# A change to a kernel

A Trainium2 kernel in raw Bass. Each change is traced through the code before it is run; then its result is given, and at the end why.

## The inputs

From the reference program:

~~~python
D_MODEL = 1024
BATCH = 1
SEQ = 1024
DEPTH = 1
DEC_BATCH = 8
DEC_SEQ = 4
PAST_LEN = 256
PAGE_SIZE = 128
H_A = 4
DK_A = 128
DV_A = 128
CONV_A = 4
DELTA_CHUNK = 64
QKV_A = 2 * H_A * DK_A + H_A * DV_A
H_B = 4
DH_B = 64
DV_B = 2 * DH_B
Q_BLOCK = 128
NUM_BUCKETS = 32
MAX_DISTANCE = 128
NEG_INF = -1e30
BRANCH_W = H_A * DV_A
D_FF = 2816
CONV_F = 3
EPS = 1e-6
SPLIT_SIZES = (QKV_A, H_A * DV_A, H_A, H_A, H_B * 2 * DH_B, H_B * 2 * DH_B, H_B * DV_B, D_MODEL, D_MODEL)
N_IN = QKV_A + H_A * DV_A + 2 * H_A + 2 * H_B * 2 * DH_B + H_B * DV_B + 2 * D_MODEL
kernel_name = 'hybrid_gdn_diffattn_convffn_step'
~~~

The reference program's inputs, by name, type and shape:

~~~text
x_prompt: float32 [1, 1024, 1024]
x_sample: float32 [8, 4, 1024]
cache_k: float32 [1, 20, 128, 4, 128]
cache_v: float32 [1, 20, 128, 4, 128]
state_delta: float32 [1, 8, 4, 128, 128]
state_conv_a: float32 [1, 8, 3, 1536]
state_conv_ffn: float32 [1, 8, 2, 5632]
page_table: int32 [8, 2]
rel_bias: float32 [32, 4]
norm_mix: float32 [1, 1024]
w_in: float32 [1, 1024, 5640]
conv_a: float32 [1, 4, 1536]
a_log: float32 [1, 4]
dt_bias: float32 [1, 4]
onorm_a: float32 [1, 128]
qnorm_b: float32 [1, 64]
knorm_b: float32 [1, 64]
lam_q1: float32 [1, 64]
lam_k1: float32 [1, 64]
lam_q2: float32 [1, 64]
lam_k2: float32 [1, 64]
subln_b: float32 [1, 128]
w_branch: float32 [1, 2, 512, 1024]
w_o: float32 [1, 1024, 1024]
norm_ffn: float32 [1, 1024]
w_up: float32 [1, 1024, 5632]
conv_f: float32 [1, 3, 5632]
conv_f_b: float32 [1, 5632]
w_down: float32 [1, 2816, 1024]
~~~

## The kernel

This version passes the check below. Parts that the changes do not touch are left out, as marked.

~~~python
import math
from contextlib import ExitStack
import numpy as np
import concourse.bass as bass
from concourse import mybir
F32 = mybir.dt.float32
F32R = mybir.dt.float32r
I32 = mybir.dt.int32
ALU = mybir.AluOpType
ACT = mybir.ActivationFunctionType
AX = mybir.AxisListType
P = 128
D = 1024
KC = D // P
SEQ = 1024
NSEQ, QN = 8, 4
NS = NSEQ * QN
T = SEQ + NS
TPAD = SEQ + 128
PT = SEQ // P
NB, BW = 3, T // 3
H = 4
DH = 128
W = H * DH
QKV = 3 * W
CA = QKV // P
# ... lines 27 to 36 left out
C_BA = QKV + W
C_Q = C_BA + 2 * H
C_K, C_V = C_Q + W, C_Q + 2 * W
C_GA = C_Q + 3 * W
C_GB = C_GA + D
LEVELS = 7
# ... lines 43 to 85 left out
class Links:
    def __init__(self, eng, sem, base=0):
        self.eng, self.sem, self.base, self.n = eng, sem, base, 0
# ... lines 89 to 107 left out
    for _ in range(3):
# ... lines 109 to 115 left out
M_END = 212800
ROW = T * 4
M_CONST = 0
M_SMALL = 11776
M_H = 12800
M_QKV = M_H + 2 * KC * TPAD * 4
M_Z = M_QKV + 2 * H * ROW + (PT + 1) * W * 4
M_OA = M_Z + H * ROW
M_OB = M_OA + 2 * H * ROW
M_BIAS = M_END - 5536
M_MIX = M_H
M_U = M_MIX + 2 * KC * ROW
# ... lines 128 to 130 left out
class Core:
    def __init__(self, nc, dram):
        self.nc, self.d, self.sems = nc, dram, []
    def put(self, name, shape, offset, dt=F32):
        return self.nc.alloc_sbuf_tensor_at(name, shape, dt, offset=SBUF + offset)
    def area(self, pre, offset, end):
        at = [offset]
        def sb(name, shape, dt=F32):
            t = self.put(f"{pre}_{name}", shape, at[0], dt)
            at[0] += -(-int(np.prod(shape[1:])) * 4 // 32) * 32
            assert at[0] <= end, (pre, name, at[0], end)
            return t
        return sb
    def ps(self, ctx, name, banks=1):
        shape = [P, 512] if banks == 1 else [P, banks, 512]
        return ctx.enter_context(self.nc.psum_tensor(name, shape, F32))
    def sem(self, name):
        self.sems.append(self.nc.alloc_semaphore(name=name))
        return self.sems[-1]
    def clear(self):
        self.nc.clear_and_free_semaphores(self.sems)
        self.sems = []
        self.nc.all_engine_barrier()
    def c(self, name, n=P):
        a, b = CONST_AT[name]
# ... lines 156 to 162 stand in the diff
            sem(n) for n in ("const_in", "small_in", "bias_rows_out", "bias_in"))
        table_ready, rows_done, rows_sb, steps, lam_e, b16_done, b16_sb = (
# ... lines 165 to 174 left out
        scratch = nc.dram_tensor("bias_rows", (H, P, ML), F32, kind="Internal").ap()
        block = ctx.enter_context(nc.Block())
# ... lines 177 to 182 stand in the diff
            for n, name in enumerate(("lam_q1", "lam_k1", "lam_q2", "lam_k2")):
                act.dma_start(lams[:, n, :], d[name].partition_broadcast(P).rearrange("p a n -> p (a n)")).then_inc(small_in, 16)
            for buf, name in ((k.qw, "qnorm_b"), (k.kw, "knorm_b"), (k.alog, "a_log"), (k.dtb, "dt_bias")):
                act.dma_start(buf[:, :], d[name].partition_broadcast(P).rearrange("p a n -> p (a n)")).then_inc(small_in, 16)
            with nc.allow_non_contiguous_dma(reason="a few columns"):
                act.dma_start(k.wmix[:, :], d["norm_mix"].rearrange("a (c p) -> p (a c)", p=P)).then_inc(small_in, 16)
# ... lines 189 to 192 left out
            act.wait_ge(steps, 4)
# ... lines 194 to 212 left out
        def _(dve):
            link = Links(dve, steps)
            link(dve.memset(rel[BUCKETS:BUCKETS + 1, :], NEG))
            dve.wait_ge(small_in, 16 * 13)
            link(dve.tensor_tensor(prod[:, :, :], lams[:, 0:4:2, :], lams[:, 1:4:2, :], ALU.mult))
            link(dve.tensor_reduce(dots[:, :], prod[:, :, :], AX.X, ALU.add))
            link(dve.tensor_copy(relb[:, :, :], over(rel[:, :], P)))
            dve.wait_ge(lam_e, 1)
            link(dve.scalar_tensor_tensor(k.lam[:, :], dots[:, 1:2], -1.0, dots[:, 0:1], ALU.mult, ALU.add))
            link(dve.tensor_scalar(k.lam[:, :], k.lam[:, :], LAM0, None, ALU.add))
            link(dve.tensor_scalar(k.subln[:, :], k.subln[:, :], 1.0 - LAM0, None, ALU.mult))
        @block.tensor
        def _(pe):
            pe.wait_ge(const_in, 16)
            pe.wait_ge(steps, 4)
            for h in range(H):
                pe.matmul(prow[h][:, 0:ML], relb[:, h, :], k.c("hot", BUCKETS + 1), start=True, stop=True).then_inc(rows_done, 1)
            pe.wait_ge(bias_in, 16 * 2 * H)
            pe.matmul(p16[:, 0:PAST + QN], k.c("spread", 4 * QN), b16[:, :], start=True, stop=True).then_inc(b16_done, 1)
# ... lines 232 to 236 left out
    if n > 1:
        body(n - 1, False, True)
# ... lines 239 to 251 stand in the diff
        sp.dma_start(self.raw[u][:, 0:src.shape[1], :], src).then_inc(self.raw_in[u], 16)
    def high(self, act, u, i, kc, first):
        act.wait_ge(self.raw_in[u], 16 * i + 16)
        if not first:
            act.wait_ge(self.used[u], i)
        act.activation(self.hi[u][:, 0:kc, :], self.raw[u][:, 0:kc, :], ACT.Copy).then_inc(self.hi_ready[u], 1)
    def low(self, dve, u, i, kc):
# ... lines 259 to 269 stand in the diff
    pe.matmul(out, w[0], a[0], start=start, stop=False)
    pe.matmul(out, w[0], a[1], start=False, stop=False)
    ins = pe.matmul(out, w[1], a[0], start=False, stop=stop)
    if stop and done is not None:
        ins.then_inc(done, 1)
def turn_stage(k):
# ... lines 276 to 306 stand in the diff
                n = n_of(t)
                eng.wait_ge(turned, t + 1)
                if t:
                    eng.wait_ge(stored, 2 * t)
                copy(k.xT[:, 4 * half:4 * half + 4, t * P:t * P + n], hd(pt[:, 2 * (t % 2) + half, :])[:, :, 0:n]).then_inc(stored, 1)
        @block.scalar
        def _(act):
            store(act, lambda o, i: act.activation(o, i, ACT.Copy), 0)
        @block.vector
        def _(dve):
            store(dve, lambda o, i: dve.tensor_copy(o, i), 1)
def norm_stage(k, pre, xT, weight, hH, hL, sb, pad):
    nc = k.nc
    with ExitStack() as ctx:
        sem = lambda n: k.sem(f"{pre}_{n}")
        squared, summed, steps, rooted, scaled, high, low, low_pool, padded = (
            sem(n) for n in ("squared", "summed", "steps", "rooted", "scaled", "high", "low", "low_pool", "padded"))
        sq = sb("sq", [P, 2, T])
        rb = sb("rb", [P, T])
# ... lines 326 to 331 stand in the diff
                if c >= 2:
                    act.wait_ge(summed, c - 1)
                act.activation(sq[:, c % 2, :], xT[:, c, :], ACT.Square).then_inc(squared, 1)
            act.wait_ge(steps, 1)
            act.activation(rb[:, :], rb[:, :], ACT.Sqrt).then_inc(rooted, 1)
            for c in range(KC):
                act.wait_ge(scaled, c + 1)
                act.activation(hH[:, c, 0:T], sq[:, c % 2, :], ACT.Copy).then_inc(high, 1)
        @block.tensor
        def _(pe):
            for c in range(KC):
                pe.wait_ge(squared, c + 1)
                for b in range(NB):
                    ins = pe.matmul(ps[:, b, 0:BW], k.c("ones"), sq[:, c % 2, b * BW:(b + 1) * BW], start=(c == 0), stop=(c == KC - 1))
                ins.then_inc(summed, 1)
        @block.gpsimd
        def _(pool):
            if pad:
                for buf in (hH, hL):
                    pool.memset(buf[:, :, T:TPAD].bitcast(F32), 0.0).then_inc(padded, 1)
            for c in range(1, KC, 2):
                pool.wait_ge(high, c + 1)
                pool.tensor_tensor(hL[:, c, 0:T], sq[:, 1, :], hH[:, c, 0:T].bitcast(F32), ALU.subtract).then_inc(low_pool, 1)
        @block.vector
        def _(dve):
# ... lines 357 to 361 left out
            def lower(c):
                dve.wait_ge(high, c + 1)
                dve.tensor_tensor(hL[:, c, 0:T], sq[:, 0, :], hH[:, c, 0:T].bitcast(F32), ALU.subtract).then_inc(low, 1)
            for c in range(KC):
                if c >= 2:
                    dve.wait_ge(*((low_pool, c // 2) if c % 2 else (low, c // 2)))
                dve.scalar_tensor_tensor(sq[:, c % 2, :], xT[:, c, :], weight[:, c:c + 1], rb[:, :], ALU.mult, ALU.mult).then_inc(scaled, 1)
                if c % 2:
                    lower(c - 1)
def conv_proj_stage(k):
    nc, d = k.nc, k.d
    R = TA - 1
    RAW = R + SEQ + NSEQ * (R + QN)
# ... lines 375 to 377 left out
    with ExitStack() as ctx:
        sem = lambda n: k.sem(f"cv_{n}")
        proj_done = [sem(f"proj{u}") for u in range(2)]
        evac_done = [sem(f"evac{u}") for u in range(2)]
# ... lines 382 to 384 left out
        saved, taps_in, taps_turned, taps_sb, zeroed, last_turned, last_sb, last_out, chain, pool_held = (
            sem(n) for n in ("saved", "taps_in", "taps_turned", "taps_sb", "zeroed", "last_turned", "last_sb", "last_out", "chain", "pool_held"))
        sb = k.area("cv", M_OA, M_BIAS)
        w = Stream(k, "cv", sb, proj_done)
        raw = [sb(f"conv_in{u}", [P, RAW]) for u in range(2)]
        acc = [sb(f"acc{u}", [P, RAW]) for u in range(2)]
        nat = sb("nat", [NH + TA, QKV])
        taps = sb("taps", [P, CA, NH + TA])
        last = sb("last", [P, CA, LAST])
        ps = [k.ps(ctx, f"cv_ps{u}", 3) for u in range(2)]
        pt = k.ps(ctx, "cv_pt", 2)
        samp = [raw[u][:, R + SEQ:RAW].rearrange("p (s c) -> p s c", s=NSEQ) for u in range(2)]
        samp_out = [acc[u][:, R + SEQ:RAW].rearrange("p (s c) -> p s c", s=NSEQ) for u in range(2)]
        w_cols = d["w_in"].rearrange("a (c p) n -> p (a c) n", p=P)
        rows = k.qkvT_dram.rearrange("c p n -> p c n")
        NPAIR = (CA + H) // 2
        CPAIR = CA // 2
        block = ctx.enter_context(nc.Block())
        @block.sync
        def _(sp):
# ... lines 405 to 408 left out
            def step(i, first, last_step):
                for u in range(2):
                    if not last_step:
                        w.load(sp, u, i + 1, w_cols[:, :, at((2 * i + 2 + u) * P, P)], False)
# ... lines 413 to 419 left out
            def both(i, first):
                step(i, first, False)
# ... lines 422 to 427 stand in the diff
            sp.dma_start(d["conv_a_prompt"].rearrange("a b r n -> (a b r) n"), nat[0:R, :]).then_inc(last_out, 16)
# ... lines 429 to 431 left out
        def _(pe):
            pe.wait_ge(taps_in, 32)
            for c in range(CA):
                if c >= 2:
                    pe.wait_ge(taps_sb, c - 1)
                pe.transpose(pt[:, c % 2, 0:NH + TA], nat[:, c * P:(c + 1) * P], k.c("ident", NH + TA)[:, 0:NH + TA]).then_inc(taps_turned, 1)
            def chunks(i, first):
                for u in range(2):
                    if not first:
                        pe.wait_ge(evac_done[u], i)
# ... lines 442 to 451 left out
        def _(act):
            for u in range(2):
                w.high(act, u, 0, KC, True)
            def conv(i, first, final):
                for u in range(2):
                    act.wait_ge(proj_done[u], i + 1)
# ... lines 458 to 461 left out
                    for b in range(NB):
                        lo, hi = b * BW, min(SEQ, (b + 1) * BW)
# ... lines 464 to 480 left out
        def _(pool):
            def save(i, first):
                for u in range(2):
                    hold(pool, evac_done[u], i + 1, pool_held)
                    c = 2 * i + u
                    pool.tensor_copy(flat(last[:, at(c), 0:R]), raw[u][:, SEQ:SEQ + R]).then_inc(saved, 1)
                    pool.tensor_copy(last[:, at(c), R:LAST].rearrange("p a (s c) -> p (a s) c", s=NSEQ),
                                     samp[u][:, :, QN:QN + R]).then_inc(saved, 1)
            loop(pool, CPAIR, save)
        @block.vector
        def _(dve):
# ... lines 492 to 494 left out
            for c in range(CA):
                dve.wait_ge(taps_turned, c + 1)
                dve.tensor_copy(taps[:, c, :], pt[:, c % 2, 0:NH + TA]).then_inc(taps_sb, 1)
            dve.wait_ge(taps_sb, CA)
            dve.wait_ge(zeroed, 2)
            def conv(i, first):
                link = Links(dve, chain, 2 * (TA + 1) * i)
                for u in range(2):
                    c = 2 * i + u
                    w.low(dve, u, i + 1, KC)
                    dve.wait_ge(evac_done[u], i + 1)
# ... lines 506 to 516 left out
            for g in range(CA // 4):
                dve.wait_ge(last_turned, g + 1)
                dve.tensor_copy(nat[0:LAST, g * W:(g + 1) * W], pt[0:LAST, g % 2, :]).then_inc(last_sb, 1)
def gate_proj_stage(k):
    nc, d = k.nc, k.d
    with ExitStack() as ctx:
        sem = lambda n: k.sem(f"gp_{n}")
        proj_done = [sem(f"proj{u}") for u in range(2)]
# ... lines 525 to 531 stand in the diff
        rows = k.gate_dram.rearrange("c p n -> p c n")
# ... lines 533 to 540 stand in the diff
                        w.load(sp, u, i + 1, w_cols[:, :, at(i * P + (C_GA + u * D + P), P)], False)
                for u in range(2):
                    hold(sp, evac_done[u], i + 1, w.sp_held)
# ... lines 544 to 548 left out
        def _(pe):
            def step(i, first):
                for u in range(2):
                    if not first:
                        pe.wait_ge(evac_done[u], i)
                    w.multiply(pe, u, i, ps[u], k.hH, k.hL, KC)
            loop(pe, KC, step)
        @block.scalar
        def _(act):
            for u in range(2):
                w.high(act, u, 0, KC, True)
            def step(i, first, final):
                for u in range(2):
                    act.wait_ge(proj_done[u], i + 1)
# ... lines 563 to 568 left out
                    ins.then_inc(evac_done[u], 1)
            loop3(act, KC, step)
        @block.vector
        def _(dve):
            for u in range(2):
                w.low(dve, u, 0, KC)
            def step(i):
                for u in range(2):
                    w.low(dve, u, i, KC)
            with dve.Fori(1, KC) as i:
                step(i)
def gates_stage(k):
# ... lines 581 to 589 stand in the diff
        th, aa, mod = (sb(s, [P, PT + 1, H]) for s in ("th", "aa", "mod"))
# ... lines 591 to 599 stand in the diff
            for t in range(PT + 1):
                cols = slice(t * P, t * P + P)
                for c in range(KC):
                    three(pe, psv[:, t, :], (k.hH[:, c, cols], k.hL[:, c, cols]), (wH[:, c, :], wL[:, c, :]), c == 0, c == KC - 1,
                          proj_done if t == PT else None)
        @block.scalar
        def _(act):
            act.wait_ge(steps, 1)
            act.activation(th[:, :, :], ba[:, :, 0:H], ACT.Tanh, scale=0.5).then_inc(acts, 1)
            act.activation(k.alog[:, :], k.alog[:, :], ACT.Exp).then_inc(acts, 1)
            act.wait_ge(steps, 4)
            act.activation(mod[:, :, :], mod[:, :, :], ACT.Exp, scale=-1.0).then_inc(acts, 1)
            act.wait_ge(acts, 3)
            act.activation(mod[:, :, :], mod[:, :, :], ACT.Ln, bias=1.0).then_inc(acts, 1)
        @block.vector
        def _(dve):
            link = Links(dve, steps)
            dve.wait_ge(w_loaded, 16)
            dve.tensor_copy(wH[:, :, :], wb[:, :, :]).then_inc(split, 1)
            dve.wait_ge(split, 1)
            dve.tensor_tensor(wL[:, :, :], wb[:, :, :], wH[:, :, :].bitcast(F32), ALU.subtract).then_inc(split, 1)
            dve.wait_ge(proj_done, 1)
# ... lines 622 to 625 left out
            dve.wait_ge(acts, 4)
# ... lines 627 to 630 left out
def delta_stage(k, sample):
    nc, d = k.nc, k.d
    pre = "ds" if sample else "dp"
    n = NS if sample else P
    levels = SLEVELS if sample else LEVELS
    steps = 1 if sample else PT
    HN = H * n
    tri, neglow = ("s_triu", "s_neglow") if sample else ("triu", "neglow")
    tot = "s_same" if sample else "ones"
    with ExitStack() as ctx:
        sem = lambda s: k.sem(f"{pre}_{s}")
# ... lines 642 to 649 left out
        sb = k.area(pre, M_H, M_QKV)
# ... lines 651 to 654 left out
        gp = sb("gp", [n, HN])
# ... lines 656 to 676 left out
        ident = k.c("ident")
        block = ctx.enter_context(nc.Block())
# ... lines 679 to 993 left out
def qkv_stage(k):
    nc, d = k.nc, k.d
# ... lines 996 to 1007 stand in the diff
        ss, r, work = (sb(s, [P, G]) for s in ("ss", "r", "work"))
        nrm = sb("nrm", [P, 2, W])
        ps = [k.ps(ctx, f"qk_ps{u}") for u in range(4)]
        pt = [k.ps(ctx, f"qk_pt{u}") for u in range(2)]
        w_cols = d["w_in"].rearrange("a (c p) n -> p (a c) n", p=P)
# ... lines 1013 to 1016 left out
        block = ctx.enter_context(nc.Block())
        NT = PT + 1
# ... lines 1019 to 1027 stand in the diff
                src = nrm[0:n_of(t), (NT + t) % 2, :]
                sp.dma_start(kp[t * P:t * P + P, :] if t < PT else ks, src).then_inc(k_out[(NT + t) % 2], 16)
            sp.wait_ge(copied, 3 * NT)
            sp.dma_start(vp.rearrange("(t p) n -> p t n", p=P), k.v[:, 0:PT, :]).then_inc(v_out, 16)
            sp.dma_start(vs, k.v[0:NS, PT, :]).then_inc(v_out, 16)
# ... lines 1033 to 1036 left out
        def _(pe):
            def turn(j):
                n = n_of(j % NT)
                pe.wait_ge(normed, j + 1)
                if j >= 2:
                    pe.wait_ge(stored, j - 1)
                for h in range(H):
                    ins = pe.transpose(pt[j % 2][:, h * P:h * P + n], nrm[0:n, j % 2, h * P:h * P + P], k.c("ident", n)[:, 0:n])
                ins.then_inc(turned, 1)
            for g in range(3):
                for t in range(NT):
# ... lines 1048 to 1052 left out
                    for c in range(KC):
                        if t == 0:
                            pe.wait_ge(w_low, KC * g + c + 1)
# ... lines 1056 to 1084 left out
        def _(dve):
# ... lines 1086 to 1096 left out
            for j in range(2 * NT):
# ... lines 1098 to 1106 left out
                if j >= 2:
                    dve.wait_ge(turned, j - 1)
# ... lines 1109 to 1116 left out
def attention_steps():
    steps = [("idle",)]
    for i in range(PT):
        steps.append(("scores", i, 0))
        if i:
            steps.append(("turn", i - 1, 0))
        steps.append(("scores", i, 1))
        if i > 4:
            steps.append(("turn", i - 1, 1))
        if i:
            steps.append(("values", i - 1))
    steps += [("turn", PT - 1, 0), ("turn", PT - 1, 1), ("values", PT - 1), ("idle",), ("norm",), ("out", 0), ("out", 1), ("store",)]
    return steps
# ... lines 1130 to 1136 stand in the diff
    GROUPS = [(i, g) for i in range(PT) for g in range(0, i + 1, 4)]
    NG = len(GROUPS)
    first_group = [GROUPS.index((i, 0)) for i in range(PT)]
    ngroups = [(i + 4) // 4 for i in range(PT)]
    with ExitStack() as ctx:
        sem = lambda s: k.sem(f"dp_{s}")
        (staged, stage_in, gb_staged, identity_set, raw_turned, sums_done, gp_ready, gc_done, gc_read, row_done, negd_ready, exps_done,
         masks_done, qk_scaled, kv_scaled, qk_turned, qkT_ready, qg_ready, kk_done, m_ready, a_ready, x_done,
         xs_ready, zu_done, zl_done, level_done, w_done, w_ready, v_done, v_ready, o_done, su_done, s_ready,
         osum_done, o_scaled, o_turned, out_ready, chain, pchain, achain, state_out, held, pool_held) = (sem(s) for s in (
             "staged", "stage_in", "gb_staged", "identity_set", "raw_turned", "sums", "gp", "gc", "gc_read", "row", "negd", "exps",
# ... lines 1148 to 1155 left out
        sb = k.area("dp", M_H, M_QKV)
        stage = sb("stage", [P, CA, P])
        gb = sb("gb", [P, 2 * H])
        gp = sb("gp", [P, HN])
# ... lines 1160 to 1176 left out
        sb = k.area("at", M_OB, M_BIAS)
# ... lines 1178 to 1180 left out
        ps = k.ps(ctx, "at_ps", 2)[:, :, :].rearrange("p a n -> p (a n)")
        pt, po = (k.ps(ctx, s) for s in ("at_pt", "at_po"))
        ident = k.c("ident")
        block = ctx.enter_context(nc.Block())
# ... lines 1185 to 1187 left out
        def halves(eng, tile, beside, begin=None):
            def body(h, first):
                if begin:
# ... lines 1191 to 1199 stand in the diff
            return at(t * P, P)
        @block.sync
        def _(sp):
            rows = k.qkvT_dram.rearrange("c p n -> p c n")
            def stage_load(t, first, side):
                if not first:
                    hold(sp, raw_turned, t, staged)
                sp.dma_start(stage[:, :, :], rows[:, :, cols(t)]).then_inc(stage_in, 16)
            halves(sp, stage_load, None)
            sp.wait_ge(s_ready, PT)
            sp.dma_start(d["delta_prompt"].rearrange("a b h p n -> p (a b h) n"), S[:, :, :]).then_inc(state_out, 16)
            sp.wait_ge(state_out, 16)
        @block.gpsimd
        def _(pool):
            def tile(t, first, side):
# ... lines 1215 to 1221 left out
                for buf in (U, L):
                    pool.tensor_copy(hd(buf[:, :]), repeat(ident, H)).then_inc(identity_set, 1)
# ... lines 1224 to 1244 left out
        def _(pe):
            def beside(h, first, q):
# ... lines 1247 to 1297 left out
            def tile(t, first, side):
                LV = LEVELS
# ... lines 1300 to 1313 left out
                pe.matmul(B[3][:, 0:HN], k.c("ones"), gp[:, :], start=True, stop=True).then_inc(row_done, 1)
                side(1)
                pe.wait_ge(qk_scaled, t + 1)
                for b, nat in enumerate((qn, kn)):
                    for h in range(H):
                        ins = pe.transpose(B[b][:, h * P:h * P + P], nat[:, h * P:h * P + P], ident)
# ... lines 1320 to 1327 left out
                side(3)
                pe.wait_ge(m_ready, t + 1)
# ... lines 1330 to 1336 stand in the diff
                        s = slice(h * P, h * P + P)
                        ins = pe.matmul(B[2][:, s], m[:, s], U[:, s] if l else ident, start=True, stop=True)
# ... lines 1339 to 1344 stand in the diff
                            ins = pe.matmul(B[0][:, s], L[:, s], xs[:, s], start=True, stop=True)
                        ins.then_inc(zu_done, 1)
                        if l < LV - 1:
# ... lines 1348 to 1352 left out
                pe.wait_ge(level_done, (2 * LV - 1) * (t + 1))
# ... lines 1354 to 1388 left out
        def _(act):
            def beside(h, first, q):
# ... lines 1391 to 1417 left out
            def tile(t, first, side):
                LV = LEVELS
# ... lines 1420 to 1468 left out
        def _(dve):
# ... lines 1470 to 1474 left out
            def beside(h, first, q):
# ... lines 1476 to 1519 left out
            def tile(t, first, side):
                LV = LEVELS
# ... lines 1522 to 1594 left out
def decode_stage(k):
# ... lines 1596 to 1598 left out
    with ExitStack() as ctx:
        sem = lambda s: k.sem(f"de_{s}")
# ... lines 1601 to 1606 left out
        sb = k.area("de", M_H, M_QKV)
# ... lines 1608 to 1627 left out
        block = ctx.enter_context(nc.Block())
# ... lines 1629 to 1633 left out
        def _(sp):
            sp.dma_start(table[:, :], d["page_table"].rearrange("(a s) g -> a (s g)", a=1)).then_inc(table_in, 16)
            sp.dma_start(ob[:, :, :], k.ob_dram.rearrange("h p n -> p h n")).then_inc(ob_in, 16)
            sp.wait_ge(table_in, 16)
            for j in range(NPG):
                page = sp.value_load(table[0:1, j:j + 1], min_val=0, max_val=pool_pages - 1)
                if j >= 4:
                    sp.wait_ge(k_turned, j - 3)
                sp.dma_start(kpg[:, j % 4, :], ck[:, at(page), :].rearrange("p a n -> p (a n)")).then_inc(k_in[j % 4], 16)
                sp.dma_start(vpg[:, j, :], cv[:, at(page), :].rearrange("p a n -> p (a n)")).then_inc(v_in, 16)
        @block.tensor
        def _(pe):
            ident = k.c("ident")
# ... lines 1647 to 1694 left out
        def _(act):
            for j in range(NPG):
                act.wait_ge(k_turned, j + 1)
                if j >= 2:
                    act.wait_ge(scored, j - 1)
                act.activation(kpT[:, j % 2, :], pk[j % 2][:, :], ACT.Copy).then_inc(k_moved, 1)
            act.wait_ge(biased, 1)
            for r in range(RG):
                act.activation(X[:, r, :], X[:, r, :], ACT.Exp, bias=nmx[:, r:r + 1], scale=0.125,
                               accum_out=sums[:, r:r + 1]).then_inc(exped, 1)
# ... lines 1705 to 1752 left out
def mix_stage(k):
    nc, d = k.nc, k.d
    with ExitStack() as ctx:
        sem = lambda s: k.sem(f"mx_{s}")
        proj_done = [sem(f"proj{u}") for u in range(2)]
# ... lines 1758 to 1760 left out
        sb = k.area("mx", M_U, M_Z)
# ... lines 1762 to 1764 left out
        ps = [k.ps(ctx, f"mx_ps{u}", 3) for u in range(2)]
        b_cols = d["w_branch"].rearrange("a b (c p) n -> p (a b) c n", p=P)
        gates = k.gate_dram.rearrange("c p n -> p c n")
        block = ctx.enter_context(nc.Block())
        act_in = ((k.oaH, k.oaL), (k.obH, k.obL))
        @block.sync
        def _(sp):
            for u in range(2):
                w.load(sp, u, 0, b_cols[:, u, :, 0:P], True)
            def step(i, first, final):
                for u in range(2):
                    if not first:
                        hold(sp, gated[u], i, w.sp_held)
                    sp.dma_start(sg[u][:, :], flat(gates[:, at(i + u * KC), :])).then_inc(gate_in[u], 16)
                if not final:
                    for u in range(2):
                        w.load(sp, u, i + 1, b_cols[:, u, :, at(i * P + P, P)], False)
            loop3(sp, KC, step)
        @block.tensor
        def _(pe):
            def step(i, first):
                for u in range(2):
                    if not first:
                        pe.wait_ge(gated[u], i)
                    w.multiply(pe, u, i, ps[u], *act_in[u], H)
            loop(pe, KC, step)
        @block.scalar
        def _(act):
            for u in range(2):
                w.high(act, u, 0, H, True)
            def step(i, first, final):
                if not final:
                    for u in range(2):
                        w.high(act, u, i + 1, H, False)
                act.wait_ge(added, i + 1)
                act.activation(flat(k.mH[:, at(i), :]), mixed[0][:, :], ACT.Copy).then_inc(high, 1)
            loop3(act, KC, step)
# ... lines 1802 to 1823 left out
def out_proj_stage(k):
    nc, d = k.nc, k.d
    with ExitStack() as ctx:
        sem = lambda s: k.sem(f"wo_{s}")
        proj_done = [sem(f"proj{u}") for u in range(2)]
        added = [sem(f"added{u}") for u in range(2)]
        x_in = sem("x_in")
        w = Stream(k, "wo", k.area("wo", M_FFN, M_END), proj_done)
        ps = [k.ps(ctx, f"wo_ps{u}", 3) for u in range(2)]
        w_cols = d["w_o"].rearrange("a (c p) n -> p (a c) n", p=P)
        block = ctx.enter_context(nc.Block())
        NP = KC // 2
        @block.sync
        def _(sp):
            for u in range(2):
                w.load(sp, u, 0, w_cols[:, :, u * P:u * P + P], True)
            sp.dma_start(k.x1T[:, :, :], k.xT_dram.rearrange("c p n -> p c n")).then_inc(x_in, 16)
            with sp.Fori(1, NP) as i:
                for u in range(2):
                    w.load(sp, u, i, w_cols[:, :, at((2 * i + u) * P, P)], False)
        @block.tensor
        def _(pe):
            def step(i, first):
                for u in range(2):
                    if not first:
                        pe.wait_ge(added[u], i)
                    w.multiply(pe, u, i, ps[u], k.mH, k.mL, KC)
            loop(pe, NP, step)
        @block.scalar
        def _(act):
            def step(i, first):
                for u in range(2):
                    w.high(act, u, i, KC, first)
            loop(act, NP, step)
# ... lines 1858 to 1870 left out
def ffn_stage(k):
    nc, d = k.nc, k.d
    R = TF - 1
    RAW = R + SEQ + NSEQ * (R + QN)
# ... lines 1875 to 1879 left out
    ND = KC // 2
    with ExitStack() as ctx:
        sem = lambda n: k.sem(f"ff_{n}")
        proj_done = [sem(f"proj{u}") for u in range(2)]
        evac_done = [sem(f"evac{u}") for u in range(2)]
# ... lines 1885 to 1887 left out
        saved, taps_turned, taps_sb, last_turned, last_sb, zeroed, chain, silu_done, made, high, u_done, pool_held, dve_held = (
            sem(n) for n in ("saved", "taps_turned", "taps_sb", "last_turned", "last_sb", "zeroed", "chain", "silu", "made", "high",
                             "u", "pool_held", "dve_held"))
        UMAX = max(UPART)
        uH, uL = (k.put(f"ff_u{s}", [P, UMAX, T], M_U + i * UMAX * ROW, F32R) for i, s in enumerate("HL"))
        sb = k.area("ff", M_FFN, M_END)
        w = Stream(k, "ff", sb, proj_done)
        raw = [sb(f"conv_in{u}", [P, RAW]) for u in range(2)]
        acc = [sb(f"acc{u}", [P, RAW]) for u in range(2)]
        last = sb("last", [P, NC, LAST])
        sb = k.area("ff", M_CONST + 1024, M_SMALL)
        nat = sb("nat", [NR, 2, 4 * P])
        taps = sb("taps", [P, NC, NR])
        ps = [k.ps(ctx, f"ff_ps{u}", 3) for u in range(2)]
        pt = k.ps(ctx, "ff_pt", 2)
# ... lines 1903 to 1909 left out
        block = ctx.enter_context(nc.Block())
        parts, c0, i0 = [], 0, 0
        for n in UPART:
            parts.append((c0, n, i0))
            c0, i0 = c0 + n, i0 + n + ND
        pairs = i0
        def rest(eng, part, up, body):
            c, n, i = part
            steps, base = (n, i) if up else (ND, i + n)
# ... lines 1919 to 1959 left out
        def _(pe):
            for q in range(NQ):
# ... lines 1962 to 1964 left out
                for c in range(4):
                    ins = pe.transpose(pt[:, q % 2, c * P:c * P + NR], nat[:, q % 2, c * P:(c + 1) * P], k.c("ident", NR)[:, 0:NR])
                ins.then_inc(taps_turned, 1)
            for part in parts:
                c0, n, i0 = part
                def up(j, i, first, final):
                    for u in range(2):
                        if not first:
# ... lines 1973 to 1983 stand in the diff
                    pe.wait_ge(saved, 4 * CF)
                if q >= 2:
                    pe.wait_ge(last_sb, q - 1)
                for c in range(4):
                    ins = pe.transpose(pt[0:LAST, q % 2, c * P:c * P + P], last[:, 4 * q + c, :], k.c("ident"))
                ins.then_inc(last_turned, 1)
        @block.scalar
        def _(act):
            for u in range(2):
                w.high(act, u, 0, KC, True)
            for part in parts:
                c0, n, i0 = part
                def up(j, i, first, final):
                    for u in range(2):
                        act.wait_ge(proj_done[u], i + 1)
                        w.high(act, u, i + 1, kc_next(part, True, final), False)
                        if not first:
                            act.wait_ge(conv_done[u], j + c0)
                            act.wait_ge(saved, (j + c0) * 4 - 2 + 2 * u)
                        for b in range(NB):
                            lo, hi = b * BW, min(SEQ, (b + 1) * BW)
                            act.activation(raw[u][:, R + lo:R + hi], ps[u][:, b, 0:hi - lo], ACT.Copy)
                        act.activation(samp[u][:, :, R:R + QN], ps[u][:, NB - 1, BW - NS:BW].rearrange("p (s c) -> p s c", s=NSEQ),
                                       ACT.Copy).then_inc(evac_done[u], 1)
                    act.wait_ge(conv_done[0], j + (c0 + 1))
                    act.activation(acc[0][:, 0:OUT], acc[0][:, 0:OUT], ACT.Silu).then_inc(silu_done, 1)
                    act.wait_ge(made, j + (c0 + 1))
# ... lines 2011 to 2021 left out
        def _(pool):
            for part in parts:
                c0, n, i0 = part
                def save(j, i, first, final):
                    for u in range(2):
                        hold(pool, evac_done[u], i + 1, pool_held)
                        c = j + (c0 + u * CF)
                        pool.tensor_copy(flat(last[:, at(c), 0:R]), raw[u][:, SEQ:SEQ + R]).then_inc(saved, 1)
                        pool.tensor_copy(last[:, at(c), R:LAST].rearrange("p a (s c) -> p (a s) c", s=NSEQ),
                                         samp[u][:, :, QN:QN + R]).then_inc(saved, 1)
                rest(pool, part, True, save)
        @block.vector
        def _(dve):
# ... lines 2035 to 2045 left out
            for part in parts:
                c0, n, i0 = part
                def up(j, i, first, final):
# ... lines 2049 to 2067 left out
                    low = lambda o, a, b: dve.tensor_tensor(o, a, b.bitcast(F32), ALU.subtract).then_inc(u_done, 2)
# ... lines 2069 to 2086 left out
def out_stage(k):
    nc, d = k.nc, k.d
    with ExitStack() as ctx:
        turned, copied = k.sem("y_turned"), k.sem("y_copied")
        y_out = [k.sem(f"y_out{u}") for u in range(2)]
        y = k.put("y", [P, 2, D], M_U)
        pt = k.ps(ctx, "y_pt", 4)
        block = ctx.enter_context(nc.Block())
        n_of = lambda t: P if t < PT else NS
        @block.sync
        def _(sp):
            for t in range(PT + 1):
                sp.wait_ge(copied, 2 * (t + 1))
                dst = d["y_prompt"][0, t * P:t * P + P, :] if t < PT else d["y_sample"].rearrange("b q n -> (b q) n")
                sp.dma_start(dst, y[0:n_of(t), t % 2, :]).then_inc(y_out[t % 2], 16)
            for u in range(2):
                sp.wait_ge(y_out[u], 16 * ((PT + 2 - u) // 2))
        @block.tensor
        def _(pe):
            for t in range(PT + 1):
                n = n_of(t)
                if t >= 2:
                    pe.wait_ge(copied, 2 * (t - 1))
                for c in range(KC):
                    ins = pe.transpose(pt[0:n, 2 * (t % 2) + c // 4, c % 4 * P:c % 4 * P + P], k.x1T[:, c, t * P:t * P + n], k.c("ident"))
                ins.then_inc(turned, 1)
        def copy_out(eng, copy, half):
            for t in range(PT + 1):
                n = n_of(t)
                eng.wait_ge(turned, t + 1)
# ... lines 2117 to 2120 left out
                copy(y[0:n, t % 2, half * 512:(half + 1) * 512], pt[0:n, 2 * (t % 2) + half, :]).then_inc(copied, 1)
        @block.scalar
        def _(act):
            copy_out(act, lambda o, i: act.activation(o, i, ACT.Copy), 0)
        @block.vector
        def _(dve):
            copy_out(dve, lambda o, i: dve.tensor_copy(o, i), 1)
def layer(nc, d):
    k = Core(nc, d)
    k.const = k.put("const", [P, CONSTS.shape[1]], M_CONST)
    sb = k.area("small", M_SMALL, M_H)
# ... lines 2132 to 2137 stand in the diff
    k.sbias = k.put("sbias", [P, PAST + QN], M_BIAS + 4096)
# ... lines 2139 to 2156 stand in the diff
    mixers_stage(k)
    k.clear()
    delta_stage(k, True)
    k.clear()
    k.obH, k.obL = k.put("obH", [P, H, T], M_OB, F32R), k.put("obL", [P, H, T], M_Z, F32R)
    decode_stage(k)
    k.clear()
    k.mH, k.mL = (k.put(n, [P, KC, T], M_MIX + i * KC * ROW, F32R) for i, n in enumerate(("mH", "mL")))
    mix_stage(k)
    k.x1T = k.put("x1T", [P, KC, T], M_X1)
# ... lines 2167 to 2194 left out
~~~

## The check

Each version is built for the chip and then run in the instruction-level simulator with its race detector on. The run must end, and the outputs must be finite and agree with the reference within bounds. A version can fail by a data race, a semaphore race, a deadlock, NaN or inf, wrong values, a read of memory that it has not written, or a refusal by the build. The simulator fills memory that was never written with NaN and refuses most reads of bytes that still belong to an earlier tile.

## Change 1, to the kernel above

~~~diff
--- before.py
+++ after.py
@@ -156,7 +156,7 @@
         return self.const[0:n, a:b]
 def load_stage(k):
     nc, d = k.nc, k.d
-    sb = k.area("ld", M_H, M_BIAS)
+    sb = k.area("ld", M_H, M_QKV)
     with ExitStack() as ctx:
         sem = lambda n: k.sem(n)
         const_in, small_in, bias_rows_out, bias_in = (
@@ -177,6 +177,13 @@
         @block.sync
         def _(sp):
             sp.dma_start(k.const[:, :], d["consts"]).then_inc(const_in, 16)
+            xp = d["x_prompt"].rearrange("a (t p) n -> p (a t) n", p=P)
+            for u in range(PT // 2):
+                sp.dma_start(k.x[:, 2 * u:2 * u + 2, :], xp[:, 2 * u:2 * u + 2, :]).then_inc(k.x_in[u], 16)
+            sp.dma_start(k.x[0:NS, PT, :], d["x_sample"].rearrange("b q n -> (b q) n")).then_inc(k.x_in[PT // 2], 16)
+            w_cols = d["w_in"].rearrange("a (c p) n -> p (a c) n", p=P)
+            sp.dma_start(k.wq[:, :, :], w_cols[:, :, C_Q:C_Q + W]).then_inc(k.wq_in, 16)
+            sp.dma_start(k.wba[:, :, :], w_cols[:, :, C_BA:C_BA + 2 * H]).then_inc(k.wba_in, 16)
         @block.scalar
         def _(act):
             act.dma_start(rel[0:BUCKETS, :], d["rel_bias"]).then_inc(small_in, 16)
@@ -239,13 +246,15 @@
 def flat(ap):
     return ap.rearrange("p a n -> p (a n)")
 class Stream:
-    def __init__(self, k, pre, sb, used):
+    def __init__(self, k, pre, sb, used, begun=None):
         self.raw, self.hi, self.lo = ([sb(f"{s}{u}", [P, KC, P], dt) for u in range(2)]
                                       for s, dt in (("raw", F32), ("hi", F32R), ("lo", F32R)))
         self.raw_in, self.hi_ready, self.lo_ready = ([k.sem(f"{pre}_{s}{u}") for u in range(2)]
                                                      for s in ("raw_in", "hi_ready", "lo_ready"))
         self.sp_held = k.sem(f"{pre}_sp_held")
         self.used = used
+        if begun:
+            self.raw_in = begun
     def load(self, sp, u, i, src, first):
         if not first:
             hold(sp, self.lo_ready[u], i, self.sp_held)
@@ -259,11 +268,11 @@
         dve.wait_ge(self.hi_ready[u], i + 1)
         dve.tensor_tensor(self.lo[u][:, 0:kc, :], self.raw[u][:, 0:kc, :], self.hi[u][:, 0:kc, :].bitcast(F32),
                           ALU.subtract).then_inc(self.lo_ready[u], 1)
-    def multiply(self, pe, u, i, ps, actH, actL, kc):
+    def multiply(self, pe, u, i, ps, actH, actL, kc, part=None):
         pe.wait_ge(self.lo_ready[u], i + 1)
         for b in range(NB):
             cols = slice(b * BW, (b + 1) * BW)
-            for c in range(kc):
+            for c in part or range(kc):
                 three(pe, ps[:, b, 0:BW], (self.hi[u][:, c, :], self.lo[u][:, c, :]), (actH[:, c, cols], actL[:, c, cols]),
                       c == 0, c == kc - 1, self.used[u] if b == NB - 1 else None)
 def three(pe, out, w, a, start, stop, done=None):
@@ -276,31 +285,23 @@
     nc, d = k.nc, k.d
     with ExitStack() as ctx:
         sem = lambda n: k.sem(f"tx_{n}")
-        x_in = [sem(f"x_in{u}") for u in range(2)]
-        turned, stored, spilled = (sem(s) for s in ("turned", "stored", "spilled"))
-        x = k.put("tx_x", [P, 2, D], M_QKV + KC * ROW)
+        turned, stored = (sem(s) for s in ("turned", "stored"))
         pt = k.ps(ctx, "tx_pt", 4)
         block = ctx.enter_context(nc.Block())
         n_of = lambda t: P if t < PT else NS
         @block.sync
         def _(sp):
-            for t in range(PT + 1):
-                if t >= 2:
-                    sp.wait_ge(turned, t - 1)
-                src = d["x_prompt"][0, t * P:t * P + P, :] if t < PT else d["x_sample"].rearrange("b q n -> (b q) n")
-                sp.dma_start(x[0:n_of(t), t % 2, :], src).then_inc(x_in[t % 2], 16)
             sp.wait_ge(stored, 2 * (PT + 1))
-            sp.dma_start(k.xT_dram.rearrange("c p n -> p c n"), k.xT[:, :, :]).then_inc(spilled, 16)
-            sp.wait_ge(spilled, 16)
+            sp.dma_start(k.xT_dram.rearrange("c p n -> p c n"), k.xT[:, :, :]).then_inc(k.x_spilled, 16)
         @block.tensor
         def _(pe):
             for t in range(PT + 1):
                 n = n_of(t)
-                pe.wait_ge(x_in[t % 2], 16 * (t // 2 + 1))
+                pe.wait_ge(k.x_in[t // 2], 16)
                 if t >= 2:
                     pe.wait_ge(stored, 2 * (t - 1))
                 for c in range(KC):
-                    ins = pe.transpose(pt[:, 2 * (t % 2) + c // 4, c % 4 * P:c % 4 * P + n], x[0:n, t % 2, c * P:c * P + P], k.c("ident", n)[:, 0:n])
+                    ins = pe.transpose(pt[:, 2 * (t % 2) + c // 4, c % 4 * P:c % 4 * P + n], k.x[0:n, t, c * P:c * P + P], k.c("ident", n)[:, 0:n])
                 ins.then_inc(turned, 1)
         def store(eng, copy, half):
             for t in range(PT + 1):
@@ -326,6 +327,10 @@
         ps = k.ps(ctx, f"{pre}_ps", 3)
         block = ctx.enter_context(nc.Block())
         banks = lambda ap: ap.rearrange("p (b n) -> p b n", b=NB)
+        if pad:
+            @block.sync
+            def _(sp):
+                sp.wait_ge(k.x_spilled, 16)
         @block.scalar
         def _(act):
             for c in range(KC):
@@ -422,6 +427,9 @@
                 out(i)
             loop(sp, CPAIR, both)
             step(CPAIR, False, False)
+            for u in range(2):
+                sp.wait_ge(w.lo_ready[u], NPAIR)
+                sp.dma_start(w.raw[u][:, :, :], w_cols[:, :, C_GA + u * D:C_GA + u * D + P]).then_inc(k.gate_w_in[u], 16)
             for u in range(2):
                 sp.wait_ge(rows_out[u], 32 * CPAIR)
             sp.wait_ge(last_sb, 3)
@@ -525,7 +533,7 @@
         evac_done = [sem(f"evac{u}") for u in range(2)]
         rows_out = [sem(f"rows_out{u}") for u in range(2)]
         sb = k.area("gp", M_OA, M_BIAS)
-        w = Stream(k, "gp", sb, proj_done)
+        w = Stream(k, "gp", sb, proj_done, k.gate_w_in)
         sig = [sb(f"sig{u}", [P, T]) for u in range(2)]
         ps = [k.ps(ctx, f"gp_ps{u}", 3) for u in range(2)]
         w_cols = d["w_in"].rearrange("a (c p) n -> p (a c) n", p=P)
@@ -533,8 +541,6 @@
         block = ctx.enter_context(nc.Block())
         @block.sync
         def _(sp):
-            for u in range(2):
-                w.load(sp, u, 0, w_cols[:, :, C_GA + u * D:C_GA + u * D + P], True)
             def step(i, first, final):
                 if not final:
                     for u in range(2):
@@ -581,9 +587,9 @@
     nc, d = k.nc, k.d
     with ExitStack() as ctx:
         sem = lambda n: k.sem(f"gt_{n}")
-        w_loaded, proj_done, steps, acts = (sem(n) for n in ("w_loaded", "proj", "steps", "acts"))
-        sb = k.area("gt", M_OA, M_BIAS)
-        wb = sb("w", [P, KC, 2 * H])
+        proj_done, steps, acts = (sem(n) for n in ("proj", "steps", "acts"))
+        sb = k.area("gt", M_BIAS - 4096, M_BIAS)
+        wb, w_loaded = k.wba, k.wba_in
         wH, wL = (sb(s, [P, KC, 2 * H], F32R) for s in ("wH", "wL"))
         split = sem("split")
         ba = sb("ba", [P, PT + 1, 2 * H])
@@ -591,9 +597,6 @@
         ps = k.ps(ctx, "gt_ps")
         psv = ps[:, 0:(PT + 1) * 2 * H].rearrange("p (t n) -> p t n", t=PT + 1)
         block = ctx.enter_context(nc.Block())
-        @block.sync
-        def _(sp):
-            sp.dma_start(wb[:, :, :], d["w_in"].rearrange("a (c p) n -> p (a c) n", p=P)[:, :, C_BA:C_BA + 2 * H]).then_inc(w_loaded, 16)
         @block.tensor
         def _(pe):
             pe.wait_ge(split, 2)
@@ -996,12 +999,12 @@
     G = 2 * H
     with ExitStack() as ctx:
         sem = lambda s: k.sem(f"qk_{s}")
-        w_loaded, w_high, w_low = (sem(s) for s in ("w", "w_high", "w_low"))
+        w_high, w_low = (sem(s) for s in ("w_high", "w_low"))
         k_out = [sem(f"k_out{u}") for u in range(2)]
         proj_done, copied, steps, normed, turned, stored, v_out, squared, passed = (
             sem(s) for s in ("proj", "copied", "steps", "normed", "turned", "stored", "v_out", "squared", "passed"))
-        sb = k.area("qk", M_Z, M_BIAS)
-        wb = sb("w", [P, KC, W])
+        sb = k.area("qk", M_Z + KC * W * 4, M_BIAS)
+        wb, w_loaded = k.wq, k.wq_in
         wH, wL = (sb(s, [P, KC, W], F32R) for s in ("wH", "wL"))
         raw = sb("raw", [P, 2, W])
         sq = sb("sq", [P, W])
@@ -1019,9 +1022,8 @@
         n_of = lambda t: P if t < PT else NS
         @block.sync
         def _(sp):
-            for g in range(3):
-                if g:
-                    sp.wait_ge(w_low, KC * g)
+            for g in range(1, 3):
+                sp.wait_ge(w_low, KC * g)
                 sp.dma_start(wb[:, :, :], w_cols[:, :, C_Q + g * W:C_Q + (g + 1) * W]).then_inc(w_loaded, 16)
             for t in range(NT):
                 sp.wait_ge(normed, NT + t + 1)
@@ -1130,7 +1132,8 @@
 def mixers_stage(k):
     nc, d = k.nc, k.d
     HN = H * P
-    STEPS = 21
+    SHARE = (1,1,1,1, 1,1,1,1,1,1,1,1,1,1,1,1,1, 1,1,1,1)
+    STEPS = sum(SHARE)
     TPH = PT // H
     attn = attention_steps()
     assert len(attn) <= TPH * STEPS
@@ -1191,9 +1194,9 @@
                     begin(h, first)
                 for n in range(TPH):
                     def side(s):
-                        q = n * STEPS + s
-                        if q < len(attn):
-                            beside(h, first, q)
+                        for q in range(n * STEPS + sum(SHARE[:s]), n * STEPS + sum(SHARE[:s + 1])):
+                            if q < len(attn):
+                                beside(h, first, q)
                     tile(h * TPH + n, first and n == 0, side)
             loop(eng, H, body)
         def cols(t):
@@ -1330,7 +1333,7 @@
                 pe.wait_ge(kv_scaled, t + 1)
                 for l in range(LV):
                     if l:
-                        pe.wait_ge(level_done, (2 * LV - 1) * t + 2 * l)
+                        pe.wait_ge(level_done, (2 * LV - 1) * t + 2 * l - 1)
                     if l == 1:
                         pe.wait_ge(a_ready, t + 1)
                     for h in range(H):
@@ -1339,6 +1342,7 @@
                     ins.then_inc(x_done, 1)
                     side(4 if l == 0 else 3 + 2 * l)
                     if l:
+                        pe.wait_ge(level_done, (2 * LV - 1) * t + 2 * l)
                         pe.wait_ge(xs_ready, (LV - 1) * t + l)
                         for h in range(H):
                             s = slice(h * P, h * P + P)
@@ -1973,11 +1977,19 @@
                             pe.wait_ge(evac_done[u], i)
                         w.multiply(pe, u, i, ps[u], k.fH, k.fL, KC)
                 def down(j, i, first, final):
+                    if type(j) is int and j == 0:
+                        pe.wait_ge(u_done, 4 * (c0 + n - 1))
+                        for u in range(2):
+                            pe.wait_ge(evac_done[u], i)
+                            w.multiply(pe, u, i, ps[u], uH, uL, n, range(n - 1))
+                        pe.wait_ge(u_done, 4 * (c0 + n))
+                        for u in range(2):
+                            w.multiply(pe, u, i, ps[u], uH, uL, n, range(n - 1, n))
+                        return
                     for u in range(2):
                         pe.wait_ge(evac_done[u], i)
                         w.multiply(pe, u, i, ps[u], uH, uL, n)
                 rest(pe, part, True, up)
-                pe.wait_ge(u_done, 4 * (c0 + n))
                 rest(pe, part, False, down)
             for q in range(NQ):
                 if q == 0:
@@ -2132,6 +2144,7 @@
     k.qw, k.kw = (sb(n, [P, 64]) for n in ("qw", "kw"))
     k.alog, k.dtb = (sb(n, [P, H]) for n in ("alog", "dtb"))
     k.wmix, k.wffn = (sb(n, [P, KC]) for n in ("wmix", "wffn"))
+    k.wba = sb("wba", [P, KC, 2 * H])
     k.onorm, k.subln, k.lam = (sb(n, [P, 1]) for n in ("onorm", "subln", "lam"))
     k.g, k.beta = (k.put(n, [P, PT + 1, H], M_BIAS + 5216 + 160 * i) for i, n in enumerate(("g", "beta")))
     k.bias = k.put("bias", [P, H, 2 * P], M_BIAS)
@@ -2139,18 +2152,23 @@
     dram = lambda name, shape: nc.dram_tensor(name, shape, F32, kind="Internal").ap()
     k.ob_dram = dram("obT_rows", (H, P, SEQ))
     k.xT_dram, k.qkvT_dram, k.gate_dram = dram("xT_rows", (KC, P, T)), dram("qkvT_rows", (CA, P, T)), dram("gate_rows", (2 * KC, P, T))
+    k.x = k.put("x", [P, PT + 1, D], M_Z + KC * W * 4)
+    k.wq = k.put("wq", [P, KC, W], M_Z)
+    k.x_in = [k.sem(f"x_in{u}") for u in range(PT // 2 + 1)]
+    k.wq_in, k.wba_in, k.x_spilled = (k.sem(n) for n in ("wq_in", "wba_in", "x_spilled"))
     load_stage(k)
     k.hH, k.hL = (k.put(n, [P, KC, TPAD], M_H + i * KC * TPAD * 4, F32R) for i, n in enumerate(("hH", "hL")))
     k.xT = k.put("xT", [P, KC, T], M_QKV)
     turn_stage(k)
-    norm_stage(k, "n1", k.xT, k.wmix, k.hH, k.hL, k.area("n1", M_QKV + KC * ROW, M_BIAS), True)
+    norm_stage(k, "n1", k.xT, k.wmix, k.hH, k.hL, k.area("n1", M_QKV + KC * ROW, M_Z), True)
     k.qT, k.kT = (k.put(n, [P, H, T], M_QKV + i * H * ROW) for i, n in enumerate(("qT", "kT")))
     k.v = k.put("v", [P, PT + 1, W], M_QKV + 2 * H * ROW)
     qkv_stage(k)
+    gates_stage(k)
+    k.clear()
     k.zT = k.put("zT", [P, H, T], M_Z)
+    k.gate_w_in = [k.sem(f"gate_w_in{u}") for u in range(2)]
     conv_proj_stage(k)
-    k.clear()
-    gates_stage(k)
     gate_proj_stage(k)
     k.oaH, k.oaL = (k.put(n, [P, H, T], M_OA + i * H * ROW, F32R) for i, n in enumerate(("oaH", "oaL")))
     k.clear()
~~~

### Trace

1. The hunks in order.
 - load_stage: area end moves from M_BIAS to M_QKV. SP gains DMAs into `k.x`, `k.wq` and `k.wba` (semaphores `k.x_in[0..4]`, `wq_in`, `wba_in`).
 - Stream: optional `begun` replaces `raw_in`; `multiply` takes `part`.
 - turn_stage: the two-slot x buffer goes; PE reads `k.x[:, t]`; the spill increments `k.x_spilled`, whose wait moves into SP of norm_stage when `pad`.
 - conv_proj: SP preloads the first gate weights into `w.raw[u]`, on `gate_w_in[u]`; gate_proj drops its own first loads.
 - gates: weights from `k.wba`, area M_BIAS-4096. qkv: weights from `k.wq`, group 0 load removed, area moved.
 - mixers: SHARE/STEPS, the loop in `side`, and the `level_done` wait split into 2l-1 and 2l.
 - ffn: first down step split at chunk n-1; the `u_done` wait moves inside.
 - layer: new tensors, new area end for norm, gates and clear moved before conv_proj.

2. Map. M_QKV = 12800+73728 = 86528; M_Z = 86528+33792+18432 = 138752; M_OA = 155648; M_OB = 189440; M_BIAS = 207264. `k.wq` is 16384 B at 138752..155136. `k.x` is 9*4096 = 36864 B at 155136..192000. Load buffers stay below 86528, so they miss both; their total is partly unprinted, with 73728 B available. `xT` is 86528..120320. The norm area holds sq 8448 and rb 4224, ending at 132992, below 138752. So `wq` survives until qkv and `x` until turn.

3. Small area, 1024 B: qw and kw 512, alog and dtb 64, wmix and wffn 64, wba 256, three one-column tensors 96. The sum is 992. It fits with 32 B over.

4. qkv area: starts at 155136. wH and wL 32768, raw 4096, sq 2048, ss/r/work 96, nrm 4096: ends at 198240, below 207264. It lies over `k.x`, whose last readers are the turn-stage transposes, two blocks earlier. The gates area needs 512+288+3*160 = 1280 of 4096 B.

5. Is `x` complete when PE reads it? t=0,1 wait `x_in[0]` for 16; t=7 waits `x_in[3]`; t=8 waits `x_in[4]`, the sample DMA of 32 rows. Each semaphore has one DMA, so 16 means all landed, as the Trainium skill's DMA page states of the full increment. For t=8 only `k.x[0:32]` is read, and exactly those rows are written.

6. Removed waits in turn: SP's `turned` wait guarded slot reuse; nine slots make it needless. The `spilled` wait moves to `sp.wait_ge(k.x_spilled, 16)` in norm. Norm only reads `xT`; qkv, which overwrites those bytes with qT and kT, comes after that block. The spill is therefore finished first.

7. qkv weights: `wq_in` has 16 from load_stage. SP then loads g=1 after `w_low` 8 and g=2 after 16, giving 32 and 48, the same totals as before. The consumers' waits on `w_loaded` are unprinted, but the alias keeps the old values. A new group is issued only after the previous has been lowered.

8. gates before conv: it reads hH/hL up to TPAD (norm's pads are written), alog, dtb and wba, with `dve.wait_ge(w_loaded, 16)`. It writes `k.g` and `k.beta` above M_BIAS+5216, which conv's area, ending at M_BIAS, does not reach. The clear that follows frees x_in, wq_in, wba_in and x_spilled; the last uses, in turn, qkv, gates and norm, precede it. `gate_w_in` is allocated after that clear and before conv.

9. Gate preload. Are the bytes the same? Both Streams are the first thing in an area at M_OA, and raw0, raw1 come first: M_OA and M_OA+4096 in both. `gp_raw` is thus read where `cv_raw` was written, and the memory is addressed physically. Is the old content still in use? NPAIR = 8; loads are i=0, then 1..6 in the loop, then 7 in `step(CPAIR, False, False)`. `lo_ready[u]` 8 means DVE finished reading load 7, and DVE waited `hi_ready`, so ACT finished too. SP waits for that 8, and load 7 is already issued by then, so there is no cycle. In gate_proj `high` waits 16*0+16, met by the preload; load i+1 adds the next 16. The counts close.

10. SHARE is 4+13+4 ones, 21, the old STEPS. attn has 1+16+7+3+7+8 = 42 entries, and TPH*STEPS = 42. `side(s)` now walks q = n*21+s to n*21+s+1, one value, so every engine's schedule is as before.

11. `level_done`: 13 increments per tile, consistent with U and L at l=0..5 and U alone at l=6. The X matmul reads `m` and `U` only; L and xs enter after the second wait, at 2l. With l=1, t=0 the first wait is 1; at l=6 it is 11. Could that count be met by L's update? If U is updated before L on one engine, no: ScalarE and VectorE queues are strict FIFO in the Trainium skill's PSUM page. The writing lines stand among those left out, so order and engine cannot be confirmed.

12. PSUM under the early start: X writes B[2]. For l≥2 its previous contents were copied to xs, and PE has already waited `xs_ready` for l-1 before the zu matmuls. For l=1 the reader is the l=0 update. Since U follows from m transposed, which is what B[2] holds, U's update would be that reader; L can come from `m` itself. B[0] and B[1] are written only after 2l. Nothing printed contradicts the split, but it is the least supported access.

13. ffn. At j=0 PE waits `u_done` 4*(c0+n-1), multiplies chunks 0..n-2 for u=0 and 1, then waits 4*(c0+n) and does chunk n-1. `start` is set at c==0 per bank, `stop` at c==kc-1, so `proj_done` rises once per u, on the last chunk of bank NB-1. Each group owns its bank (3 banks per u), so an open group in another bank is not cleared: the skill's PSUM page limits a `first_mm` clear to one bank. If n were 1, `range(0)` is falsy and the full range would run first; 22 chunks split into UPART make that unlikely.

14. Does later j lose its wait? Only if j=0 is not a Python int: then the removed `pe.wait_ge(u_done, 4 * (c0 + n))` has no replacement. `rest` is mostly left out; it passes first and final flags, which suggests peeled ends. With j=0 peeled, all later steps follow it in PE's order. The u_done increments printed are DVE's, two at a time, and four per chunk fits the thresholds. No cycle: the last up step's ACT and DVE work does not depend on down's matmuls.

15. Weighing: memory moves, counters and clears all close. The riskiest new access is X reading U under `level_done` 2l-1, supported by the second wait at 2l for L and by the FIFO order of one updating engine, whose lines are unseen; next is the peeled j=0. Should the `level_done` split fail, a data race would be met first. The forecast is that the version passes.

Verdict before the run: it passes the check (chance of passing: 79 in 100).

### Result

The version read memory that it had not written, or went out of bounds.

~~~text
RuntimeError: Attempt to read data for sbuf tensor gp_raw0_3263 (id: 66) accessed memory that's potentially conflicting with
  - cv_raw0_2424 (line 135, 
~~~

## Trying a fix

The message, cut after `line 135`, names a read of `gp_raw0` (3263, id 66) on bytes still held by `cv_raw0_2424`; line 135 is the allocation in `put`. Both streams put `raw0` at `M_OA`. Change 1 makes SP of `conv_proj_stage` write the first gate weights through `w.raw[u]`, there `cv_raw`. `gate_proj_stage` no longer loads slot 0, so `high(act, u, 0, KC, True)` is the first access through `gp_raw0`, before any write through it. Equal addresses, on which step 9 relied, do not pass ownership between tensors. `raw1` has the same slip. A repair must give writer and readers one handle. Passing the conv stream's buffers on keeps the early DMA. `k.x`, `k.wq` and `k.wba` already use one handle each from write to read.

~~~diff
--- before.py
+++ after.py
@@ -255,5 +255,5 @@
         self.used = used
         if begun:
-            self.raw_in = begun
+            self.raw, self.raw_in = begun
     def load(self, sp, u, i, src, first):
         if not first:
@@ -392,4 +392,5 @@
         sb = k.area("cv", M_OA, M_BIAS)
         w = Stream(k, "cv", sb, proj_done)
+        k.gate_raw = w.raw
         raw = [sb(f"conv_in{u}", [P, RAW]) for u in range(2)]
         acc = [sb(f"acc{u}", [P, RAW]) for u in range(2)]
@@ -534,5 +535,5 @@
         rows_out = [sem(f"rows_out{u}") for u in range(2)]
         sb = k.area("gp", M_OA, M_BIAS)
-        w = Stream(k, "gp", sb, proj_done, k.gate_w_in)
+        w = Stream(k, "gp", sb, proj_done, (k.gate_raw, k.gate_w_in))
         sig = [sb(f"sig{u}", [P, T]) for u in range(2)]
         ps = [k.ps(ctx, f"gp_ps{u}", 3) for u in range(2)]
~~~

The preload, both gate reads and all later gate loads now name `cv_raw0` or `cv_raw1`. The unused `gp_raw` pair still reserves the first 8192 bytes of its area, so `hi` and `lo` cannot overlap the shared buffers, and no address or semaphore count moves. The run had not reached the mixers or the feed-forward stage: the split `level_done` wait and the peeled `j` of `down` rest partly on left-out lines and are the main remaining risk. Chance of passing: 82 in 100.

The patched version passed the check.

The run confirms that one handle for writer and readers satisfies the check; the patched version was not run on a chip. Addresses, DMAs and waits are as before the patch, so it only quiets the check while the program does the same. It gives up no overlap and no part of the change. The unused `gp_raw` pair could instead be left unallocated in `Stream`, with the gate area begun 8192 bytes later. The `level_done` split and the peeled `j` passed in this run, but no run tested either alone.

## Why change 1 failed

The deciding rule comes from the stated check: most reads of bytes that still belong to an earlier tile are refused. Before the change, the two `w.load(..., True)` calls in `gate_proj_stage` wrote each buffer under its own name before its first read. By the printed code a chip would read the intended weights after `gate_w_in` reached 16; only the checker objects.

The trace in hindsight. Step 9 is the failure. It saw that one tensor is read where another was written, and closed the point with "the memory is addressed physically". That is true of the chip, but the check also keeps track of the tensor to which the bytes belong. The constructor line `self.raw_in = begun`, beside an unconditional `sb(f"{s}{u}", ...)` and the deleted first loads, showed a tensor with no write under its own name before its first read.

The step's other counts hold: NPAIR is 8, the loads are 0 to 7, and `lo_ready` reaches 8 before the preload.

Step 15 fell with step 9: its statement that the memory moves all close, and its forecast of a pass, were false. It ranked the `level_done` split as riskiest and named a race as the likely failure. The patched version keeps that split and the peeled j=0 of step 14, and no fault was reported there. Step 3's 992 bytes and step 10's 42 entries recount correctly.

To carry over. When a load is moved ahead into an earlier stage, check that the later stage reads through the same tensor that the load wrote; this checker refuses most reads through a second allocation at the same address that has not itself been written, even where the bytes are right.
